# A change to a kernel

A Trainium2 kernel in Tile. Each change is traced through the code before it is run; then its result is given, and at the end why.

## The inputs

From the reference program:

~~~python
D_MODEL = 2048
BATCH = 1
SEQ = 512
DEPTH = 1
HEAD_DIM = 128
D_MIX = D_MODEL
FOX_HEADS = 8
NSA_HEADS = 8
NSA_KV_HEADS = 2
NSA_GROUP = NSA_HEADS // NSA_KV_HEADS
CMP_LEN = 32
CMP_STRIDE = 16
CMP_HIDDEN = 2 * HEAD_DIM
SLC_LEN = 64
SLC_TOPK = 16
WINDOW = 512
Q_BLOCK = 128
D_FF = ((8 * D_MODEL // 3 + 255) // 256) * 256
ROPE_THETA = 10000.0
NORM_EPS = 1e-6
MASK_VALUE = -1e30
SEL_BONUS = 1e6
D_IN = (3 * FOX_HEADS * HEAD_DIM + FOX_HEADS + NSA_HEADS * HEAD_DIM
        + 6 * NSA_KV_HEADS * HEAD_DIM + 3 * NSA_HEADS)
kernel_name = "hymba_fox_nsa_adaln_block"
_drawn_inputs = setup_inputs
def setup_inputs(seed: int = 0) -> dict:
    key = jax.random.key(seed)
    ks = jax.random.split(key, 24)
    f32 = jnp.float32
    nrm = lambda k, shape, s: jax.random.normal(k, shape, f32) * s
    L = DEPTH
    x = jax.random.normal(ks[0], (BATCH, SEQ, D_MODEL), f32)
    c = jax.random.normal(ks[1], (BATCH, D_MODEL), f32)
    offset = jax.random.randint(ks[2], (BATCH, 1), 0, 1024, dtype=jnp.int32)
    positions = offset + jnp.arange(SEQ, dtype=jnp.int32)[None, :]
    return {
        "x": x,
        "c": c,
        "positions": positions,
        "w_ada": nrm(ks[3], (L, D_MODEL, 6 * D_MODEL), 0.5 * D_MODEL ** -0.5),
        "b_ada": nrm(ks[4], (L, 6 * D_MODEL), 0.02),
        "norm_attn": 1.0 + nrm(ks[5], (L, D_MODEL), 0.02),
        "norm_ffn": 1.0 + nrm(ks[6], (L, D_MODEL), 0.02),
        "w_in": nrm(ks[7], (L, D_MODEL, D_IN), D_MODEL ** -0.5),
        "b_fgate": 2.0 + nrm(ks[8], (L, FOX_HEADS), 0.5),
        "cmp_pos": nrm(ks[9], (L, CMP_LEN, HEAD_DIM), 0.02),
        "w_kc1": nrm(ks[10], (L, CMP_LEN * HEAD_DIM, CMP_HIDDEN), (CMP_LEN * HEAD_DIM) ** -0.5),
        "w_kc2": nrm(ks[11], (L, CMP_HIDDEN, HEAD_DIM), CMP_HIDDEN ** -0.5),
        "w_vc1": nrm(ks[12], (L, CMP_LEN * HEAD_DIM, CMP_HIDDEN), (CMP_LEN * HEAD_DIM) ** -0.5),
        "w_vc2": nrm(ks[13], (L, CMP_HIDDEN, HEAD_DIM), CMP_HIDDEN ** -0.5),
        "beta_fox": 1.0 + nrm(ks[14], (L, FOX_HEADS * HEAD_DIM), 0.02),
        "beta_nsa": 1.0 + nrm(ks[15], (L, NSA_HEADS * HEAD_DIM), 0.02),
        "w_out": nrm(ks[16], (L, D_MIX, D_MODEL), D_MIX ** -0.5),
        "w_gate": nrm(ks[17], (L, D_MODEL, D_FF), D_MODEL ** -0.5),
        "w_up": nrm(ks[18], (L, D_MODEL, D_FF), D_MODEL ** -0.5),
        "w_down": nrm(ks[19], (L, D_FF, D_MODEL), D_FF ** -0.5),
        "final_norm": 1.0 + nrm(ks[20], (D_MODEL,), 0.02),
    }
def setup_inputs(seed=0):
    import zlib
    import numpy as np
    out = dict(_drawn_inputs(seed))
    spreads = {}
    factors = {'norm_attn': 8.0,
     'norm_ffn': 8.0,
     'cmp_pos': 8.0,
     'beta_fox': 8.0,
     'beta_nsa': 8.0,
     'final_norm': 2.878}
    for name, (base, spread) in spreads.items():
        noise = np.random.default_rng([zlib.crc32(name.encode()), seed]).standard_normal(out[name].shape)
        drawn = base * np.exp(spread * noise) if base else spread * noise
        out[name] = __import__('jax').numpy.asarray(drawn.astype(out[name].dtype))
    for name, factor in factors.items():
        out[name] = (out[name] * factor).astype(out[name].dtype)
    return out
~~~

## The kernel

This version passes the check below. Parts that the changes do not touch are left out, as marked.

~~~python
from contextlib import ExitStack
import numpy as np
import concourse.bass as bass
import concourse.tile as tile
from concourse import mybir
from concourse._compat import with_exitstack
F32 = mybir.dt.float32
F32R = mybir.dt.float32r
I32 = mybir.dt.int32
AF = mybir.ActivationFunctionType
OP = mybir.AluOpType
AX = mybir.AxisListType
P = 128
T = 512
NT = T // P
D = 2048
ND = D // P
DFF = 5632
HD = 128
FH = 8
NH = 8
EPS = 1e-6
ADW = 8
LAG = 2
LAGS = (3, 4, 5), (2, 3, 4)
R_C, R_D, R_F, R_V = 1.0, 1.2, 1.0, 0.6
SCALE = HD ** -0.5
NCMP = 31
C_QF, C_KF, C_VF, C_FL = 0, 1024, 2048, 3072
C_QN, C_KC, C_VC = 3080, 4104, 4360
C_KS, C_VS, C_KW, C_VW, C_GN = 4616, 4872, 5128, 5384, 5640
D_IN = 5664
MAGIC = 12582912.0
TWO_PI = 6.283185307179586
PI_C = 3.1415925
GC = 0.7978845608028654
K_ID, K_FRQ, K_NEG, K_ONE = 0, 128, 129, 257
K_TRI, K_CM, K_CN = 258, 770, 898
K_ALL = 1026
# ... lines 40 to 56 left out
def _pi_parts():
    out, rest = [], TWO_PI
    for _ in range(3):
        e = 2.0 ** (np.floor(np.log2(rest)) - 7)
        v = np.floor(rest / e) * e
        out.append(float(v))
        rest -= v
    out.append(float(np.float32(rest)))
    return out
@with_exitstack
def hymba_block(ctx: ExitStack, tc: tile.TileContext, x, c, positions, w_ada, b_ada, norm_attn,
# ... lines 68 to 74 left out
    def pool(stack, name, bufs=1, **kw):
        return stack.enter_context(tc.tile_pool(name=name, bufs=bufs, **kw))
    con = pool(ctx, "con")
# ... lines 78 to 82 left out
    def uid(s):
        n_uid[0] += 1
        return f"{s}_{n_uid[0]}"
    SETS = {"mm": 4, "s": 3, "o": 1}
    BANKS_A = ["mm"] * 4
    BANKS_B = ["s", "s", "s", "o"]
    ctx.enter_context(tc.manual_schedule(engines={mybir.EngineType.SP}))
    def bank(tag, shape=(P, T)):
        return ps.tile(list(shape), F32, tag=tag, name=uid("ps" + tag), bufs=SETS[tag])
    def split_ap(t):
        return t.bitcast(F32)
    cs = con.tile([P, K_TRI], F32, name="cs")
# ... lines 95 to 97 left out
    ident_r = con.tile([P, P], F32R, name="ident_r")
    mneg_r = con.tile([P, P], F32R, name="mneg_r")
    st = ExitStack()
    early = pool(st, "early")
    st.enter_context(tc.manual_schedule())
    crow = early.tile([P, ND], F32, name="crow")
    nc.sync.dma_start(crow, c[0].rearrange("(p j) -> p j", j=ND))
    xtok = {}
    for t in range(NT):
        for g in range(2):
            xt = early.tile([P, D // 2], F32, tag="adw", name=uid("xtok"), bufs=ADW)
            nc.sync.dma_start(xt, x[t * P:(t + 1) * P, g * 1024:(g + 1) * 1024])
            xtok[t, g] = xt
    rows1 = early.tile([P, P], F32, name="rows1")
# ... lines 112 to 114 left out
    rows2 = early.tile([64, P], F32, name="rows2")
# ... lines 116 to 119 left out
    posi = early.tile([P, T], I32, name="posi")
    nc.gpsimd.dma_start(posi, positions.to_broadcast([P, T]))
    bfg = con.tile([P, FH], F32, name="bfg")
    nc.gpsimd.dma_start(bfg, b_fgate.to_broadcast([P, FH]))
    sl = con.tile([P, ND], F32, name="sl")
    se = con.tile([P, ND], F32, name="se")
# ... lines 126 to 129 left out
    def rstd_of(ssum, n, name):
        v = con.tile([P, NT], F32, name=name)
        r = con.tile([P, NT], F32, name=name + "r")
        s = con.tile([P, NT], F32, name=name + "s")
        nc.vector.tensor_scalar(v, ssum, 1.0 / n, EPS, op0=OP.mult, op1=OP.add)
        nc.scalar.activation(s, v, AF.Sqrt)
        nc.vector.tensor_scalar(v, v, -0.5, None, op0=OP.mult)
        nc.vector.reciprocal(r, s)
        nc.vector.tensor_tensor(s, r, r, op=OP.mult)
        nc.vector.tensor_tensor(s, s, v, op=OP.mult)
        nc.vector.scalar_tensor_tensor(r, s, 1.5, r, op0=OP.add, op1=OP.mult)
        return r
    def rows_of(r, tag, name):
        b = bank(tag)
        for t in range(NT):
            nc.tensor.matmul(b[:, t * P:(t + 1) * P], r[:, t:t + 1].to_broadcast([P, P]), ident,
                             start=True, stop=True)
        s = con.tile([P, T], F32, tag="rbc", name=uid(name), bufs=1)
        nc.scalar.copy(s, b)
        return s
    ssq = con.tile([P, NT], F32, name="ssq")
    ssq4 = early.tile([P, NT, 4], F32, name="ssq4")
    xT = early.tile([P, ND, T], F32, name="xT")
    tags = BANKS_A + BANKS_B
    for t in range(NT):
        for g in range(4):
            src = xtok[t, g // 2][:, g % 2 * T:(g % 2 + 1) * T]
# ... lines 157 to 160 left out
            junk = early.tile([P, T], F32, tag="mt", name=uid("junk"), bufs=2)
# ... lines 162 to 164 left out
            else:
                nc.vector.scalar_tensor_tensor(junk, src, 1.0, src, op0=OP.mult, op1=OP.mult,
                                               accum_out=ssq4[:, t, g:g + 1])
                nc.scalar.copy(dst, b)
    nc.vector.tensor_reduce(ssq, ssq4, axis=AX.X, op=OP.add)
    vec = con.tile([P, P + 64], F32, name="vec")
    b = bank("s")
    nc.tensor.transpose(b[:, 0:P], rows1, ident)
    nc.vector.tensor_copy(vec[:, 0:P], b[:, 0:P])
    b = bank("s")
    nc.tensor.transpose(b[:, 0:64], rows2, ident[0:64, 0:64])
    nc.vector.tensor_copy(vec[:, P:], b[:, 0:64])
    b_mod = vec[:, 0:96]
    n_attn, n_ffn = vec[:, 96:112], vec[:, 112:128]
    beta = vec[:, 128:144]
    fin = vec[:, 144:160]
    posT = vec[:, 160:192]
    rstd1 = rows_of(rstd_of(ssq, D, "rs1"), "mm", "rbc1")
    mod = con.tile([P, 96], F32, name="mod")
    def load_w(parts, ct, nk=2, extra=None, src=None, width=T, bufs=3):
        halves = fetch_w(parts, ct, nk, extra, src, width, bufs)
        return halves()
    def fetch_w(parts, ct, nk=2, extra=None, src=None, width=T, bufs=3):
        pl = src or wts
        wr = pl.tile([P, nk, width], F32, tag="wr", name=uid("wr"), bufs=bufs)
        w = 0
        for part, n in parts:
            nc.sync.dma_start(wr[:, :, w:w + n], part(ct * nk * P, nk))
            w += n
        def halves(lo=nc.vector):
            wh = pl.tile([P, nk, width], F32R, tag="wh", name=uid("wh"), bufs=2)
            wl = pl.tile([P, nk, width], F32R, tag="wl", name=uid("wl"), bufs=2)
            todo = [(slice(0, w), wr[:, :, 0:w])]
            if extra is not None:
                e = extra[:, ct * nk:(ct + 1) * nk, :]
                todo.append((slice(w, w + e.shape[2]), e))
            for s, v in todo:
                nc.scalar.copy(wh[:, :, s], v)
                lo.tensor_tensor(wl[:, :, s], v, split_ap(wh)[:, :, s], op=OP.subtract)
            return wh, wl
        return halves
    def cols(wd, c0, n):
        def f(r0, nk):
            return wd[r0:r0 + nk * P, c0:c0 + n].rearrange("(k p) n -> p k n", p=P)
        return (f, n)
    def cols2(wd, c0, step, cnt, n):
        return [cols(wd, c0 + i * step, n) for i in range(cnt)]
    def mm_ws(dst, wh, wl, k, w0, ah, al, first, last):
        w = slice(w0, w0 + P)
        nc.tensor.matmul(dst, wh[:, k, w], ah, start=first, stop=False)
        nc.tensor.matmul(dst, wh[:, k, w], al, start=False, stop=False)
        nc.tensor.matmul(dst, wl[:, k, w], ah, start=False, stop=last)
    def mm_as(dst, wh, wl, ah, al, first, last, **kw):
        nc.tensor.matmul(dst, ah, wh, start=first, stop=False, **kw)
        nc.tensor.matmul(dst, al, wh, start=False, stop=False, **kw)
        nc.tensor.matmul(dst, ah, wl, start=False, stop=last, **kw)
    def gemm(parts, a, nchunk, outs, extra=None, order=None, n_ada=0, n_cmp=0, n_att=0, k0=0, k1=None,
             hook=None):
        order = list(range(nchunk)) if order is None else order
        for ct in range(k0 // 2, (nchunk if k1 is None else k1) // 2):
            wh, wl = load_w(parts, order[2 * ct] // 2, extra=extra)
            pump(side_ada, n_ada)
            pump(side_cmp, n_cmp)
            pieces = [x for o in outs for x in bank_pieces(o)]
            for n, piece in enumerate(pieces):
                for k in range(2):
                    i = ct * 2 + k
                    piece(wh, wl, k, a[order[i]], i == 0, i == nchunk - 1)
                if 2 * n + 2 in (len(pieces) - len(pieces) % 2, 2 * len(pieces)):
                    att.run(n_att)
            if hook is not None:
                hook(ct)
    def bank_pieces(out):
        kind, w0, n, b = out
        def ws(wh, wl, k, ahl, first, last):
            mm_ws(b, wh, wl, k, w0, *ahl, first, last)
        def tok(t):
            ts = slice(t * P, (t + 1) * P)
            def f(wh, wl, k, ahl, first, last):
                ah, al = ahl[0][:, ts], ahl[1][:, ts]
                if kind == "as":
                    mm_as(b[t][:, 0:n], wh[:, k, w0:w0 + n], wl[:, k, w0:w0 + n], ah, al, first, last)
                else:
                    pick = [v[:, k, 0:3 * P].rearrange("p (a b) -> p a b", b=P)[:, 0::2, :]
                            if kind == "as02" else v[:, k, w0:w0 + n] for v in (wh, wl)]
                    mm_as(b[t // 2][:, t % 2, :], pick[0], pick[1], ah, al,
                          first and t % 2 == 0, last, skip_group_check=True)
            return f
        return [ws] if kind == "ws" else [tok(t) for t in range(NT)]
    class Attention:
        def __init__(self):
            self.queue, self.wait, self.pv, self.credit = [], [], None, 0.0
        def step(self):
            if self.pv is not None:
                self.pv()
                self.pv = None
            if len(self.wait) >= LAG or (self.wait and not self.queue):
                it = self.wait.pop(0)
                it[1]()
                self.pv = it[2]
            if self.queue:
                it = self.queue.pop(0)
                it[0]()
                self.wait.append(it)
        def busy(self):
            return bool(self.queue or self.wait or self.pv)
        def run(self, n):
            self.credit += n
            while self.credit >= 1:
                self.credit -= 1
                if self.busy():
                    self.step()
        def drain(self):
            while self.busy():
                self.step()
    att = Attention()
    side_ada, side_cmp = [], []
    def pump(side, n):
        while n and side:
            try:
                next(side[0])
                n -= 1
            except StopIteration:
                side.pop(0)
    def ada_block(pl, sec, j, width, nj, raw, tag, bufs, pe=False):
        acc = pl.tile([P, width], F32, tag="acc", name=uid("acc"), bufs=2048 // (4 * width))
        c0 = sec * D + j * width
        src = w_ada[:, c0:c0 + width].rearrange("(p q) n -> p q n", q=ND)
        n = width // P
        b = bank("mm") if pe else None
        fresh, opened = True, False
        for q0 in range(0, ND, nj):
            wr = raw.tile([P, nj, width], F32, tag=tag, name=uid("ad"), bufs=bufs)
            nc.sync.dma_start(wr, src[:, q0:q0 + nj, :])
            for q in range(nj):
                s = sl[:, q0 + q:q0 + q + 1]
                if pe and q % 2:
                    for i in range(n):
                        nc.tensor.matmul(b[:, i:i + 1], wr[:, q, i * P:(i + 1) * P], s,
                                         start=not opened, stop=False, skip_group_check=True)
                        opened = True
                elif fresh:
                    nc.vector.tensor_scalar(acc, wr[:, q, :], s, None, op0=OP.mult)
                    fresh = False
                else:
                    nc.vector.scalar_tensor_tensor(acc, wr[:, q, :], s, acc, op0=OP.mult, op1=OP.add)
            yield
        b = b or bank("mm" if pe else "s")
        for i in range(n):
            nc.tensor.matmul(b[:, i:i + 1], acc[:, i * P:(i + 1) * P], one_col, start=not opened, stop=True,
                             skip_group_check=True)
        m0 = sec * ND + j * n
        nc.vector.tensor_tensor(mod[:, m0:m0 + n], b[:, 0:n], b_mod[:, m0:m0 + n], op=OP.add)
    a_vec = con.tile([P, 2, ND], F32, name="a_vec")
    def scale_vec(which, i0, n):
        s0 = (1 if which == 0 else 4) * ND + i0
        nv = n_attn if which == 0 else n_ffn
        nc.vector.scalar_tensor_tensor(a_vec[:, which, i0:i0 + n], mod[:, s0:s0 + n], 1.0,
                                       nv[:, i0:i0 + n], op0=OP.add, op1=OP.mult)
    def act_tile(name, i):
        h = act.tile([P, T], F32R, tag="ah", name=uid(name + "h"), bufs=ND)
        l = act.tile([P, T], F32R, tag="al", name=uid(name + "l"), bufs=ND)
        return h, l
    def modulate(which, i, src, rb, pl):
        return modulate_b(*modulate_a(which, i, src, rb, pl))
    def modulate_a(which, i, src, rb, pl):
        sh = mod[:, (0 if which == 0 else 3) * ND + i:(0 if which == 0 else 3) * ND + i + 1]
        t = pl.tile([P, T], F32, tag="mt", name=uid("mt"), bufs=2)
        nc.vector.scalar_tensor_tensor(t, src, a_vec[:, which, i:i + 1], rb, op0=OP.mult, op1=OP.mult)
        h, l = act_tile("u", i)
        nc.scalar.activation(h, t, AF.Identity, bias=sh)
        return h, l, t, sh
    def modulate_b(h, l, t, sh):
        nc.vector.scalar_tensor_tensor(l, t, sh, split_ap(h), op0=OP.add, op1=OP.subtract)
        return h, l
    cosT = sinT = None
    def tables():
# ... lines 342 to 346 left out
        cosT = con.tile([P, T], F32, tag="cos", name="cosT")
        sinT = con.tile([P, T], F32, tag="sin", name="sinT")
        ang = early.tile([P, T], F32, name="ang")
# ... lines 350 to 353 left out
        for dst, turn in ((sinT, 0.0), (cosT, 0.25)):
            kk = early.tile([P, T], F32, tag="kk", name=uid("kk"))
# ... lines 356 to 380 left out
    NJ = ND // 2
    def w_pair(j):
        return (fetch_w(p_s0, j), fetch_w(p_s1, j, src=early, width=3 * P, bufs=2)) if j < NJ else None
    def units(j, halves):
        out = []
        for (wh, wl), outs in zip(halves, (o_s0, o_s1)):
            out += [[(wh, wl, k, o) for o in outs] for k in range(2)]
        if j == NJ - 1:
            out = out[2:] + out[:2]
        return [x for part in out for x in part]
    xsp = dram.tile([ND, P, T], F32, name="xsp")
    SLOTS = 8 * NJ
    def due(step, what):
        for n in range(7, SLOTS, 8):
            if step == n + LAGS[n == SLOTS - 1][what]:
                return n
    def on_dve(n):
        return n % 2 == 0
    tiles, accs, accs2, sums, halves, fetched, todo = {}, {}, {}, {}, {}, {}, []
    extra_work = tables()
    step = 0
    while step < SLOTS + 6 or todo:
        j, r = divmod(step, 8)
        if j < NJ:
            sec, q0 = (1, 0)[r // 4], 4 * (r % 4)
            tiles[step] = early.tile([P, 4, 256], F32, tag="adw", name=uid("ad"), bufs=ADW)
# ... lines 407 to 411 left out
        if 0 <= n < SLOTS:
            key, q0 = n // 4, 4 * (n % 4)
            if q0 == 0:
                accs[key] = early.tile([P, 256], F32, tag="acc", name=uid("acc"), bufs=4)
# ... lines 416 to 422 left out
            for q in (2,) if on_dve(n) else (2, 3):
                sc1 = sl[:, q0 + q:q0 + q + 1]
                if q0 + q == 2:
                    accs2[key] = early.tile([P, 256], F32, tag="acc2", name=uid("acc2"), bufs=4)
                    nc.scalar.activation(accs2[key], tiles[n][:, q, :], AF.Copy, scale=sc1)
                else:
                    tm = early.tile([P, 256], F32, tag="tm", name=uid("tm"), bufs=2)
# ... lines 430 to 470 left out
    at = ExitStack()
    pa = pool(at, "pa")
    pb = pool(at, "pb")
    ca = pa.tile([P, K_ALL - K_CM], F32, name="ca")
    nc.sync.dma_start(ca, cst[:, K_CM:])
    cmask, cneg = ca[:, 0:P], ca[:, P:]
    def sc_tile(name):
        return pa.tile([P, T], F32, tag="sc", name=uid(name), bufs=5)
    def pair(tag, bufs, name, shape=(P, T)):
        return (pa.tile(list(shape), F32R, tag=tag + "h", name=uid(name + "h"), bufs=bufs),
                pa.tile(list(shape), F32R, tag=tag + "l", name=uid(name + "l"), bufs=bufs))
    def roped(src, dst, scale, ct, snt, n):
        sw = sc_tile("sw")[:, 0:n]
        r = sc_tile("r")[:, 0:n]
        nc.scalar.activation(sw[0:64], src[64:128], AF.Copy, scale=scale)
        nc.scalar.activation(sw[64:128], src[0:64], AF.Copy, scale=scale)
        nc.vector.scalar_tensor_tensor(r, src, scale, ct, op0=OP.mult, op1=OP.mult)
        nc.gpsimd.tensor_tensor(sw, sw, snt, op=OP.mult)
        nc.gpsimd.tensor_tensor(r, r, sw, op=OP.add)
        h, l = dst
        nc.scalar.copy(h, r)
        nc.vector.tensor_tensor(l, r, split_ap(h), op=OP.subtract)
    def evac_pair(src, dst, scale=None):
        h, l = dst
        if scale is None:
            nc.scalar.copy(h, src)
            nc.vector.tensor_tensor(l, src, split_ap(h), op=OP.subtract)
        else:
            nc.scalar.activation(h, src, AF.Copy, scale=scale)
            nc.vector.scalar_tensor_tensor(l, src, scale, split_ap(h), op0=OP.mult, op1=OP.subtract)
    qn = {}
    kn = {}
# ... lines 503 to 505 left out
    def v_tiles():
        return (pb.tile([P, NT, 256], F32R, tag="vh", name=uid("vh"), bufs=2),
                pb.tile([P, NT, 256], F32R, tag="vl", name=uid("vl"), bufs=2))
    def v_banks():
        return [bank("mm", (P, 2, 256)) for _ in range(2)]
    def v_evac(bks):
        vt = v_tiles()
        for i in range(2):
            evac_pair(bks[i], (vt[0][:, 2 * i:2 * i + 2, :], vt[1][:, 2 * i:2 * i + 2, :]))
        return vt
    def q_tmp(name):
        return pa.tile([P, T], F32, tag="qh", name=uid(name), bufs=6)
    kch = pa.tile([P, 2, 32], F32R, name="kch")
    kcl = pa.tile([P, 2, 32], F32R, name="kcl")
    vch = pa.tile([P, 2, P], F32R, name="vch")
    vcl = pa.tile([P, 2, P], F32R, name="vcl")
    def compress(which, w1, w2d):
        A = pb.tile([P, 2, 16, 2, 32], F32, tag="pt" + "hl"[which], name=uid("cA"), bufs=1)
        for g in range(2):
            for s in range(2):
                nc.vector.tensor_tensor(
                    A[:, s, :, g, :], S0[2 * which + g].rearrange("p (b l) -> p l b", l=16),
                    posT[:, 16 * s:16 * s + 16].unsqueeze(2).to_broadcast([P, 16, 32]), op=OP.add)
        yield
        hb = [bank("s", (P, 2, NCMP)) for _ in range(2)]
        for l0 in range(0, 32, 2):
            wr = pa.tile([P, 2, 256], F32, tag="ql", name=uid("w1"), bufs=6)
            nc.sync.dma_start(wr, w1[l0 * P:(l0 + 2) * P, :].rearrange("(l p) n -> p l n", p=P))
            for l in range(l0, l0 + 2):
                s = l // 16
                for m in range(2):
                    nc.tensor.matmul(hb[m], wr[:, l - l0, m * P:(m + 1) * P],
                                     A[:, s, l % 16, :, s:s + NCMP], start=l == 0, stop=l == 31)
            yield
        w2 = q_tmp("w2")[:, 0:2 * P].rearrange("p (m n) -> p m n", n=P)
        nc.sync.dma_start(w2, w2d.rearrange("(m p) n -> p m n", p=P))
        ht = pa.tile([P, 2, 2, 32], F32, name=f"ht{which}")
        nc.vector.memset(ht, 0.0)
        for m in range(2):
            g1 = pa.tile([P, 2, NCMP], F32, tag="g1", name=uid("g1"))
            g2 = pa.tile([P, 2, NCMP], F32, tag="g2", name=uid("g2"))
            nc.scalar.copy(g1, hb[m])
            nc.vector.tensor_tensor(g2, g1, g1, op=OP.mult)
            nc.vector.tensor_scalar(g2, g2, 0.044715 * GC, GC, op0=OP.mult, op1=OP.add)
            nc.vector.tensor_tensor(g2, g2, g1, op=OP.mult)
            nc.scalar.activation(g2, g2, AF.Tanh)
            nc.vector.tensor_scalar(g2, g2, 1.0, 0.5, op0=OP.add, op1=OP.mult)
            nc.vector.tensor_tensor(ht[:, m, :, 0:NCMP], g1, g2, op=OP.mult)
        yield
        if which == 0:
            b = bank("s", (P, 2, 32))
            for m in range(2):
                nc.tensor.matmul(b, w2[:, m, :], ht[:, m], start=m == 0, stop=m == 1)
            sw = pa.tile([P, 2, 32], F32, name="kcsw")
            kr = pa.tile([P, 2, 32], F32, name="kcr")
            nc.vector.memset(kr, 0.0)
            nc.scalar.copy(sw[0:64], b[64:128])
            nc.scalar.copy(sw[64:128], b[0:64])
            for g in range(2):
                nc.vector.tensor_tensor(kr[:, g, 0:NCMP], b[:, g, 0:NCMP], cosT[:, 31::16], op=OP.mult)
                nc.vector.tensor_tensor(sw[:, g, 0:NCMP], sw[:, g, 0:NCMP], sinT[:, 31::16], op=OP.mult)
                nc.vector.tensor_tensor(kr[:, g, 0:NCMP], kr[:, g, 0:NCMP], sw[:, g, 0:NCMP], op=OP.add)
            nc.scalar.copy(kch, kr)
            nc.vector.tensor_tensor(kcl, kr, split_ap(kch), op=OP.subtract)
        else:
            for g in range(2):
                b = bank("s", (P, P))
                for m in range(2):
                    hr = pa.tile([P, 4, 32], F32, tag="hr", name=uid("hr"), bufs=1)
                    nc.vector.tensor_copy(hr, ht[:, m, g:g + 1, :].to_broadcast([P, 4, 32]))
                    nc.tensor.matmul(b, hr.rearrange("p a b -> p (a b)"), w2[:, m, :],
                                     start=m == 0, stop=m == 1)
                evac_pair(b, (vch[:, g, :], vcl[:, g, :]))
        yield
    side_cmp.append(compress(0, w_kc1, w_kc2))
    side_cmp.append(compress(1, w_vc1, w_vc2))
    wsm = q_tmp("wsm").rearrange("p (k n) -> p k n", n=32)
    nc.sync.dma_start(wsm[:, :, 0:8], w_in[:, C_FL:C_FL + 8].rearrange("(k p) n -> p k n", p=P))
    nc.sync.dma_start(wsm[:, :, 8:32], w_in[:, C_GN:C_GN + 24].rearrange("(k p) n -> p k n", p=P))
    tri = q_tmp("tri")
    nc.sync.dma_start(tri, cst[:, K_TRI:K_TRI + T])
    bks = [bank("mm", (P, 288)) for _ in range(NT)]
    gemm(cols2(w_in, C_VS, 512, 2, P), u, ND, [("as", 0, 288, bks)], extra=wsm, n_cmp=2)
    zsm = pa.tile([P, NT, 32], F32, name="zsm")
    vn = {0: v_tiles()}
    for t in range(NT):
        nc.scalar.copy(zsm[:, t, :], bks[t][:, 256:288])
        evac_pair(bks[t][:, 0:256], (vn[0][0][:, t, :], vn[0][1][:, t, :]))
    lf = pa.tile([P, NT, 8], F32, name="lf")
    la = pa.tile([P, NT, 8], F32, name="la")
    lb = pa.tile([P, NT, 8], F32, name="lb")
# ... lines 597 to 600 left out
    nc.vector.tensor_scalar(lb, lf, 0.0, None, op0=OP.min)
    nc.vector.tensor_tensor(lf, lb, la, op=OP.subtract)
    gate = pa.tile([P, NT, 24], F32, name="gate")
    nc.scalar.activation(gate, zsm[:, :, 8:32], AF.Exp, scale=-1.0)
# ... lines 605 to 610 left out
    cumd = dram.tile([8, 4, T], F32, name="cumd")
    cum = [pa.tile([8, T], F32R, tag="sc", name=f"cum{i}", bufs=5) for i in range(4)]
    nc.scalar.copy(cum[0], b[0:8, :])
    nc.vector.tensor_tensor(cum[1], b[0:8, :], split_ap(cum[0]), op=OP.subtract)
    for i in range(2):
        nc.vector.tensor_scalar(cum[2 + i], split_ap(cum[i]), -1.0, None, op0=OP.mult)
    for i in range(4):
        nc.gpsimd.dma_start(cumd[:, i, :], split_ap(cum[i]))
    side_ada.extend(ada_block(pa, sec, j, 512, 2, wts, "wr", 3) for sec in (2, 3, 4) for j in range(4))
    def z_qn(g, **kw):
        Z = [bank("mm") for _ in range(4)]
        gemm([cols(w_in, C_QN + 512 * g, 512)], u, ND, [("ws", i * P, P, Z[i]) for i in range(4)], **kw)
        for i in range(4):
            qn[4 * g + i] = pair("q", 6, "qn")
            roped(Z[i], qn[4 * g + i], SCALE, cosT, sinT, T)
    z_qn(0, n_cmp=3, n_ada=1)
    pump(side_cmp, 1000)
    osp = dram.tile([FH + NH, P, T], F32, name="osp")
    osum = {}
    of = {}
    def branch_items(qp, kp, vp, v0, gcol, bias, pv_done, obank, first, pre=None):
        box = {}
        def score(t):
            def f():
                n = (t + 1) * P
                qs = slice(t * P, n)
                s = bank("s")[:, 0:n]
                nc.tensor.matmul(s, qp[0][:, qs], kp[0][:, 0:n], start=True, stop=False)
                nc.tensor.matmul(s, qp[0][:, qs], kp[1][:, 0:n], start=False, stop=False)
                nc.tensor.matmul(s, qp[1][:, qs], kp[0][:, 0:n], start=False, stop=False)
                if bias is not None:
                    L, R, r0 = bias
                    nc.tensor.matmul(s, L[r0:r0 + 4, qs], R[r0:r0 + 4, 0:n], start=False, stop=False)
                nc.tensor.matmul(s[:, qs], ident_r, mneg_r, start=False, stop=True)
                mx = pa.tile([P, 1], F32, tag="mx", name=uid("mx"), bufs=4)
                ls = pa.tile([P, 1], F32, tag="ls", name=uid("ls"), bufs=4)
                nc.vector.tensor_reduce(mx, s, axis=AX.X, op=OP.max, negate=True)
                p = sc_tile("p")[:, 0:n]
                nc.scalar.activation(p, s, AF.Exp, bias=mx, accum_out=ls)
                nc.vector.reciprocal(ls, ls)
                if gcol is not None:
                    nc.vector.tensor_tensor(ls, ls, gate[:, t, gcol:gcol + 1], op=OP.mult)
                nc.vector.tensor_scalar(p, p, ls, None, op0=OP.mult)
                box["p", t] = p
            return f
        def flip(t):
            def f():
                if t == 0:
                    box["h"] = pb.tile([P, NT, T], F32R, tag="pth", name=uid("pth"), bufs=1)
                    box["l"] = pb.tile([P, NT, T], F32R, tag="ptl", name=uid("ptl"), bufs=1)
                qs = slice(t * P, (t + 1) * P)
                tb = bank("s", (P, NT, P))
                for k in range(t + 1):
                    nc.tensor.transpose(tb[:, k, :], box["p", t][:, k * P:(k + 1) * P], ident)
                nc.scalar.copy(box["h"][:, 0:t + 1, qs], tb[:, 0:t + 1, :])
                nc.vector.tensor_tensor(box["l"][:, 0:t + 1, qs], tb[:, 0:t + 1, :],
                                        split_ap(box["h"])[:, 0:t + 1, qs], op=OP.subtract)
            return f
        def pv():
            if first:
                obank["o"] = bank("o")
                if pre is not None:
                    pre(obank["o"])
            for k in range(NT):
                vh, vl = vp[0][:, k, v0:v0 + P], vp[1][:, k, v0:v0 + P]
                o = obank["o"][:, k * P:]
                nc.tensor.matmul(o, vh, box["h"][:, k, k * P:], start=first and pre is None and k == 0,
                                 stop=False)
                nc.tensor.matmul(o, vh, box["l"][:, k, k * P:], start=False, stop=False)
                nc.tensor.matmul(o, vl, box["h"][:, k, k * P:], start=False,
                                 stop=pv_done is not None and k == NT - 1)
            if pv_done is not None:
                pv_done(obank["o"])
        return [(score(t), flip(t), pv if t == NT - 1 else None) for t in range(NT)]
    def head_out(grp, h):
        def f(ob):
            keep = grp == 0 and h >= FH - 2
            o = pb.tile([P, T], F32, tag="of", name=uid("of"), bufs=2) if keep else sc_tile("o")
            nc.scalar.copy(o, ob)
            if not keep:
                nc.scalar.dma_start(osp[8 * grp + h], o)
            of[h] = o
            if h == 0:
                osum[grp] = [pa.tile([P, T], F32, tag="osum", name=f"osum{grp}")]
                nc.scalar.activation(osum[grp][0], ob, AF.Square)
                return
            sq = sc_tile("sq")
            nc.scalar.activation(sq, ob, AF.Square)
            if keep and h == FH - 1:
                osum[grp].append(sq)
            else:
                nc.gpsimd.tensor_tensor(osum[grp][0], osum[grp][0], sq, op=OP.add)
        return f
    def sum_rstd(tiles, n, tag, name):
        b = bank(tag)
        for i, a in enumerate(tiles):
            for t in range(NT):
                nc.tensor.matmul(b[:, t:t + 1], a[:, t * P:(t + 1) * P], one_col, start=i == 0 and t == 0,
                                 stop=i == len(tiles) - 1, skip_group_check=True)
        return rstd_of(b[:, 0:NT], n, name)
    def nsa_items(g):
        box = {}
        def score(t):
            def f():
                qs = slice(t * P, (t + 1) * P)
                sb = bank("s", (P, 4, 32))
                for i in range(4):
                    q = qn[4 * g + i]
                    nc.tensor.matmul(sb[:, i, :], q[0][:, qs], kch[:, g, :], start=True, stop=False)
                    nc.tensor.matmul(sb[:, i, :], q[0][:, qs], kcl[:, g, :], start=False, stop=False)
                    nc.tensor.matmul(sb[:, i, :], q[1][:, qs], kch[:, g, :], start=False, stop=True)
                p = sc_tile("pc")[:, 0:P].rearrange("p (h b) -> p h b", b=32)
                mneg = cneg[:, 32 * t:32 * t + 32][:, None, :].to_broadcast([P, 4, 32])
                mone = cmask[:, 32 * t:32 * t + 32][:, None, :].to_broadcast([P, 4, 32])
                nc.vector.tensor_tensor(p, sb, mneg, op=OP.add)
                m4 = pa.tile([P, 4], F32, tag="m4", name=uid("m4"), bufs=2)
                nc.vector.tensor_reduce(m4, p, axis=AX.X, op=OP.max)
                nc.vector.tensor_tensor(p, p, m4.unsqueeze(2).to_broadcast([P, 4, 32]), op=OP.subtract)
                nc.scalar.activation(p, p, AF.Exp)
                nc.vector.tensor_tensor(p, p, mone, op=OP.mult)
                nc.vector.tensor_reduce(m4, p, axis=AX.X, op=OP.add)
                nc.vector.tensor_scalar(m4, m4, 1e-30, None, op0=OP.max)
                nc.vector.reciprocal(m4, m4)
                nc.vector.tensor_tensor(m4, m4, gate[:, t, 12 * g:12 * g + 12:3], op=OP.mult)
                nc.vector.tensor_tensor(p, p, m4.unsqueeze(2).to_broadcast([P, 4, 32]), op=OP.mult)
                box["p", t] = p
            return f
        def flip(t):
            def f():
                if t == 0:
                    box["c"] = pair("k", 6, "pc")
                qs = slice(t * P, (t + 1) * P)
                tb = bank("s", (P, P))
                nc.tensor.transpose(tb, box["p", t].rearrange("p h b -> p (h b)"), ident)
                evac_pair(tb, (box["c"][0][:, qs], box["c"][1][:, qs]))
            return f
        items = [(score(t), flip(t), None) for t in range(NT)]
        def cmp_pv(i):
            def f(ob):
                r = slice(32 * i, 32 * i + 32)
                pch, pcl = box["c"]
                nc.tensor.matmul(ob, vch[r, g, :], pch[r, :], start=True, stop=False)
                nc.tensor.matmul(ob, vch[r, g, :], pcl[r, :], start=False, stop=False)
                nc.tensor.matmul(ob, vcl[r, g, :], pch[r, :], start=False, stop=False)
            return f
        for i in range(4):
            h = 4 * g + i
            ob = {}
            items += branch_items(qn[h], kn["s", g], vn[g], 0, 3 * h + 1, None, None, ob, True, cmp_pv(i))
            items += branch_items(qn[h], kn["w", g], vn[g], P, 3 * h + 2, None, head_out(1, h), ob, False)
        return items
    att.queue += nsa_items(0)
    bks = v_banks()
    bkk = bank("mm")
    gemm(cols2(w_in, C_VS + P, 256, 3, P), u, ND, [("ws", P, P, bkk), ("as02", 0, 2 * P, bks)],
         n_ada=1, n_att=R_C)
# ... lines 767 to 770 left out
    att.queue += nsa_items(1)
    rs_n = {}
    L = R = None
    y = {}
    def mix_chunk(src, i, rb):
        nc.vector.scalar_tensor_tensor(src, src, beta[:, i:i + 1], rb, op0=OP.mult, op1=OP.mult)
        h, l = act_tile("y", i)
        nc.scalar.copy(h, src)
        eng = nc.gpsimd if i % 2 else nc.vector
        eng.tensor_tensor(l, src, split_ap(h), op=OP.subtract)
        y[i] = (h, l)
    def reload(i):
        o = sc_tile("or")
        nc.sync.dma_start(o, osp[i])
        return o
    def mix_nsa():
        while "r" not in rs_n:
            yield
        rb = rows_of(rs_n["r"], "s", "rbn")
        yield
        for h in range(NH):
            mix_chunk(reload(8 + h), 8 + h, rb)
            yield
    side_mix = [mix_nsa()]
    def mix_hook(ct):
        if ct >= 1:
            pump(side_mix, 1 if ct == 1 else 2)
    for pr in range(4):
        Z = [bank("mm") for _ in range(4)]
# ... lines 800 to 802 left out
        for i in range(2):
            q = pair("q", 6, "qf")
            evac_pair(Z[i], q, SCALE)
            k = pair("k", 6, "kf")
            evac_pair(Z[2 + i], k)
            qk.append((q, k))
        bks = v_banks()
        gemm([cols(w_in, C_VF + 256 * pr, 256)], u, ND, [("as2", 0, 256, bks)], n_ada=1, n_att=R_V,
             hook=mix_hook if pr == 3 else None)
        vf = v_evac(bks)
        if pr % 2 == 0:
            L = con.tile([P, T], F32R, tag="cos", name=uid("L"))
            R = con.tile([P, T], F32R, tag="sin", name=uid("R"))
            nc.vector.memset(split_ap(L), 1.0)
            nc.vector.memset(split_ap(R), 1.0)
            for i in range(4):
                h = 2 * pr + i
                nc.gpsimd.dma_start(split_ap(L)[32 * i:32 * i + 2, :], cumd[h, 0:2, :])
                nc.gpsimd.dma_start(split_ap(R)[32 * i + 2:32 * i + 4, :], cumd[h, 2:4, :])
        if pr == 0:
            att.queue.append((lambda: None,
                              lambda: rs_n.update(r=sum_rstd(osum[1], NH * HD, "s", "rsn")), None))
        for i in range(2):
            h = 2 * pr + i
            att.queue += branch_items(qk[i][0], qk[i][1], vf, i * P, None, (L, R, 32 * (h % 4)),
                                      head_out(0, h), {}, True)
    while "r" not in rs_n:
        att.step()
    pump(side_mix, 1000)
    def out_group(i0, n, tags):
        Z = [bank(t) for t in tags[:n]]
        return [cols(w_out, i0 * P, n * P)], y, ND, [("ws", m * P, P, Z[m]) for m in range(n)]
    order = list(range(8, 16)) + [6, 7, 0, 1, 2, 3, 4, 5]
    g0 = out_group(0, 4, BANKS_A)
    gemm(*g0, order=order, n_ada=2, n_att=1.25, k1=8)
    att.drain()
    rb = rows_of(sum_rstd(osum[0], FH * HD, "o", "rsf"), "o", "rbf")
    fox = order[8:]
    def fox_hook(ct):
        for h in fox[2 * ct:2 * ct + 2]:
            mix_chunk(of[h] if h >= FH - 2 else reload(h), h, rb)
    g1 = out_group(4, 2, BANKS_B)
    gemm(*g1, order=order, n_ada=1, k1=8, hook=fox_hook)
    pump(side_ada, 1000)
    at.close()
    ft = ExitStack()
    pf = pool(ft, "pf")
    hT = [pf.tile([P, T], F32, name=f"hT{i}") for i in range(ND)]
    def add_sq(src, i, acc, name):
        if i == 0:
            acc.append(pf.tile([P, T], F32, tag="osum", name=name))
            nc.scalar.activation(acc[0], src, AF.Square)
            return
        sq = pf.tile([P, T], F32, tag="sq", name=uid("sq"), bufs=3)
        nc.scalar.activation(sq, src, AF.Square)
        if i < ND - 2:
            nc.gpsimd.tensor_tensor(acc[0], acc[0], sq, op=OP.add)
        else:
            acc.append(sq)
    def res_add(i0, Z, sec, acc, name):
        for m in range(len(Z)):
            i = i0 + m
            nc.vector.scalar_tensor_tensor(hT[i], Z[m], mod[:, sec * ND + i:sec * ND + i + 1], hT[i],
                                           op0=OP.mult, op1=OP.add)
            if acc is not None:
                add_sq(hT[i], i, acc, name)
    hsum = []
    for i0, n, g in ((0, 4, g0), (4, 2, g1), (6, 4, BANKS_A), (10, 4, BANKS_B), (14, 2, BANKS_A)):
        k0 = 8 if i0 < 6 else 0
        if i0 >= 6:
            g = out_group(i0, n, g)
        def x_hook(ct):
            if ct == k0 // 2 + 2:
                for i in range(i0, i0 + n):
                    nc.sync.dma_start(hT[i], xsp[i])
        gemm(*g, order=order, k0=k0, hook=x_hook)
        res_add(i0, [o[3] for o in g[3]], 2, hsum, "hsum")
    scale_vec(1, 0, ND)
    rb = rows_of(sum_rstd(hsum, D, "mm", "rs2"), "mm", "rb2")
    u2 = [modulate(1, i, hT[i], rb, pf) for i in range(ND)]
    side_ada.extend(ada_block(pf, 5, j, 512, 2, wts, "wr", 3) for j in range(4))
    phases = [range(0, 3), range(3, 6), range(6, 9), range(9, 11)]
    fsum = []
    which = [0]
    def banks4():
        which[0] ^= 1
        return [bank(t) for t in (BANKS_A if which[0] else BANKS_B)]
    for ph in phases:
        a = []
        for g in ph:
            G = banks4()
            gemm([cols(w_gate, 512 * g, 512)], u2, ND, [("ws", m * P, P, G[m]) for m in range(4)], n_ada=1)
            sg = []
            for m in range(4):
                s = pf.tile([P, T], F32, tag="sg", name=uid("sg"), bufs=5)
                nc.scalar.activation(s, G[m], AF.Silu)
                sg.append(s)
            U = banks4()
            gemm([cols(w_up, 512 * g, 512)], u2, ND, [("ws", m * P, P, U[m]) for m in range(4)], n_ada=1)
            for m in range(4):
                nc.vector.tensor_tensor(sg[m], sg[m], U[m], op=OP.mult)
                h = pf.tile([P, T], F32R, tag="fh", name=uid("fh"), bufs=12)
                l = pf.tile([P, T], F32R, tag="fl", name=uid("fl"), bufs=12)
                nc.scalar.copy(h, sg[m])
                nc.vector.tensor_tensor(l, sg[m], split_ap(h), op=OP.subtract)
                a.append((h, l))
        nk = 4 * len(ph)
        for g in range(4):
            Z = banks4()
            gemm([cols(w_down[512 * ph[0]:], 512 * g, 512)], a, nk,
                 [("ws", m * P, P, Z[m]) for m in range(4)])
            res_add(4 * g, Z, 5, fsum if ph is phases[-1] else None, "fsum")
    rf = sum_rstd(fsum, D, "mm", "rs3")
    for i in range(ND):
        nc.scalar.activation(hT[i], hT[i], AF.Copy, scale=fin[:, i:i + 1])
    for t in range(NT):
        for g in range(4):
# ... lines 920 to 922 left out
            ot = pf.tile([P, T], F32, tag="sg", name=uid("ot"), bufs=5)
# ... lines 924 to 929 left out
_INS = ["x", "c", "positions", "w_ada", "b_ada", "norm_attn", "norm_ffn", "w_in", "b_fgate", "cmp_pos",
        "w_kc1", "w_kc2", "w_vc1", "w_vc2", "beta_fox", "beta_nsa", "w_out", "w_gate", "w_up", "w_down",
        "final_norm"]
def kernel(**inputs):
# ... lines 934 to 937 left out
    for name in _INS + ["cst"]:
        a = _constants() if name == "cst" else np.ascontiguousarray(inputs[name])
        arrays[f"in_{name}_dram"] = a
        args.append(nc.dram_tensor(f"in_{name}_dram", a.shape, mybir.dt.from_np(a.dtype),
                                   kind="ExternalInput").ap())
    args.append(nc.dram_tensor("out_0_dram", (1, T, D), F32, kind="ExternalOutput").ap())
# ... lines 944 to 948 left out
~~~

## The check

Each version is built for the chip and then run in the instruction-level simulator with its race detector on. The run must end, and the outputs must be finite and agree with the reference within bounds. A version can fail by a data race, a semaphore race, a deadlock, NaN or inf, wrong values, a read of memory that it has not written, or a refusal by the build. The simulator fills memory that was never written with NaN and refuses most reads of bytes that still belong to an earlier tile. Tile gives a tile its slot at its first write; tiles of one tag take their slots in the order in which the code first writes them, while other ready work may be reordered; a deadlock over slots is found when the kernel is built.

## Change 1, to the kernel above

~~~diff
--- before.py
+++ after.py
@@ -139,12 +139,11 @@
         nc.vector.tensor_tensor(s, s, v, op=OP.mult)
         nc.vector.scalar_tensor_tensor(r, s, 1.5, r, op0=OP.add, op1=OP.mult)
         return r
-    def rows_of(r, tag, name):
+    def rows_of(r, tag, s):
         b = bank(tag)
         for t in range(NT):
             nc.tensor.matmul(b[:, t * P:(t + 1) * P], r[:, t:t + 1].to_broadcast([P, P]), ident,
                              start=True, stop=True)
-        s = con.tile([P, T], F32, tag="rbc", name=uid(name), bufs=1)
         nc.scalar.copy(s, b)
         return s
     ssq = con.tile([P, NT], F32, name="ssq")
@@ -179,8 +178,9 @@
     beta = vec[:, 128:144]
     fin = vec[:, 144:160]
     posT = vec[:, 160:192]
-    rstd1 = rows_of(rstd_of(ssq, D, "rs1"), "mm", "rbc1")
+    rstd1 = rows_of(rstd_of(ssq, D, "rs1"), "mm", early.tile([P, T], F32, name="rstd1"))
     mod = con.tile([P, 96], F32, name="mod")
+    spare, n_split = [], [0]
     def load_w(parts, ct, nk=2, extra=None, src=None, width=T, bufs=3):
         halves = fetch_w(parts, ct, nk, extra, src, width, bufs)
         return halves()
@@ -192,8 +192,13 @@
             nc.sync.dma_start(wr[:, :, w:w + n], part(ct * nk * P, nk))
             w += n
         def halves(lo=nc.vector):
-            wh = pl.tile([P, nk, width], F32R, tag="wh", name=uid("wh"), bufs=2)
-            wl = pl.tile([P, nk, width], F32R, tag="wl", name=uid("wl"), bufs=2)
+            n_split[0] += 1
+            if spare and n_split[0] % 3 == 0:
+                both = spare[0].tile([P, 2, nk, width], F32R, tag="wx", name=uid("wx"), bufs=1)
+                wh, wl = both[:, 0], both[:, 1]
+            else:
+                wh = pl.tile([P, nk, width], F32R, tag="wh", name=uid("wh"), bufs=2)
+                wl = pl.tile([P, nk, width], F32R, tag="wl", name=uid("wl"), bufs=2)
             todo = [(slice(0, w), wr[:, :, 0:w])]
             if extra is not None:
                 e = extra[:, ct * nk:(ct + 1) * nk, :]
@@ -520,7 +525,7 @@
     vch = pa.tile([P, 2, P], F32R, name="vch")
     vcl = pa.tile([P, 2, P], F32R, name="vcl")
     def compress(which, w1, w2d):
-        A = pb.tile([P, 2, 16, 2, 32], F32, tag="pt" + "hl"[which], name=uid("cA"), bufs=1)
+        A = pb.tile([P, 2, 16, 2, 32], F32, tag="wx", name=uid("cA"), bufs=1)
         for g in range(2):
             for s in range(2):
                 nc.vector.tensor_tensor(
@@ -625,9 +630,9 @@
             roped(Z[i], qn[4 * g + i], SCALE, cosT, sinT, T)
     z_qn(0, n_cmp=3, n_ada=1)
     pump(side_cmp, 1000)
+    spare.append(pb)
     osp = dram.tile([FH + NH, P, T], F32, name="osp")
     osum = {}
-    of = {}
     def branch_items(qp, kp, vp, v0, gcol, bias, pv_done, obank, first, pre=None):
         box = {}
         def score(t):
@@ -656,47 +661,39 @@
         def flip(t):
             def f():
                 if t == 0:
-                    box["h"] = pb.tile([P, NT, T], F32R, tag="pth", name=uid("pth"), bufs=1)
-                    box["l"] = pb.tile([P, NT, T], F32R, tag="ptl", name=uid("ptl"), bufs=1)
-                qs = slice(t * P, (t + 1) * P)
+                    for c in "hl":
+                        box[c] = pb.tile([P, 3 * NT + 1, P], F32R, tag="pt" + c, name=uid("pt"), bufs=1)
                 tb = bank("s", (P, NT, P))
                 for k in range(t + 1):
                     nc.tensor.transpose(tb[:, k, :], box["p", t][:, k * P:(k + 1) * P], ident)
-                nc.scalar.copy(box["h"][:, 0:t + 1, qs], tb[:, 0:t + 1, :])
-                nc.vector.tensor_tensor(box["l"][:, 0:t + 1, qs], tb[:, 0:t + 1, :],
-                                        split_ap(box["h"])[:, 0:t + 1, qs], op=OP.subtract)
+                evac_pair(tb[:, 0:t + 1, :], [box[c][:, t:4 * t + 1:3, :] for c in "hl"])
             return f
         def pv():
             if first:
                 obank["o"] = bank("o")
                 if pre is not None:
                     pre(obank["o"])
-            for k in range(NT):
-                vh, vl = vp[0][:, k, v0:v0 + P], vp[1][:, k, v0:v0 + P]
-                o = obank["o"][:, k * P:]
-                nc.tensor.matmul(o, vh, box["h"][:, k, k * P:], start=first and pre is None and k == 0,
-                                 stop=False)
-                nc.tensor.matmul(o, vh, box["l"][:, k, k * P:], start=False, stop=False)
-                nc.tensor.matmul(o, vl, box["h"][:, k, k * P:], start=False,
-                                 stop=pv_done is not None and k == NT - 1)
+            n = 3 * NT
+            for i, (vi, pi, k) in enumerate([(vi, 0, k) for k in range(NT) for vi in range(2)]
+                                            + [(0, 1, k) for k in range(NT)]):
+                nc.tensor.matmul(obank["o"][:, k * P:], vp[vi][:, k, v0:v0 + P],
+                                 box["hl"[pi]][:, 4 * k:3 * k + NT, :], start=first and pre is None and i == 0,
+                                 stop=pv_done is not None and i == n - 1)
             if pv_done is not None:
                 pv_done(obank["o"])
         return [(score(t), flip(t), pv if t == NT - 1 else None) for t in range(NT)]
     def head_out(grp, h):
         def f(ob):
-            keep = grp == 0 and h >= FH - 2
-            o = pb.tile([P, T], F32, tag="of", name=uid("of"), bufs=2) if keep else sc_tile("o")
+            o = sc_tile("o")
             nc.scalar.copy(o, ob)
-            if not keep:
-                nc.scalar.dma_start(osp[8 * grp + h], o)
-            of[h] = o
+            nc.scalar.dma_start(osp[8 * grp + h], o)
             if h == 0:
                 osum[grp] = [pa.tile([P, T], F32, tag="osum", name=f"osum{grp}")]
                 nc.scalar.activation(osum[grp][0], ob, AF.Square)
                 return
             sq = sc_tile("sq")
             nc.scalar.activation(sq, ob, AF.Square)
-            if keep and h == FH - 1:
+            if grp == 0 and h == FH - 1:
                 osum[grp].append(sq)
             else:
                 nc.gpsimd.tensor_tensor(osum[grp][0], osum[grp][0], sq, op=OP.add)
@@ -786,7 +783,7 @@
     def mix_nsa():
         while "r" not in rs_n:
             yield
-        rb = rows_of(rs_n["r"], "s", "rbn")
+        rb = rows_of(rs_n["r"], "s", q_tmp("rbn"))
         yield
         for h in range(NH):
             mix_chunk(reload(8 + h), 8 + h, rb)
@@ -832,18 +829,19 @@
     def out_group(i0, n, tags):
         Z = [bank(t) for t in tags[:n]]
         return [cols(w_out, i0 * P, n * P)], y, ND, [("ws", m * P, P, Z[m]) for m in range(n)]
-    order = list(range(8, 16)) + [6, 7, 0, 1, 2, 3, 4, 5]
+    order = list(range(8, 16)) + list(range(8))
     g0 = out_group(0, 4, BANKS_A)
     gemm(*g0, order=order, n_ada=2, n_att=1.25, k1=8)
     att.drain()
-    rb = rows_of(sum_rstd(osum[0], FH * HD, "o", "rsf"), "o", "rbf")
+    rb = rows_of(sum_rstd(osum[0], FH * HD, "o", "rsf"), "o", q_tmp("rbf"))
     fox = order[8:]
     def fox_hook(ct):
         for h in fox[2 * ct:2 * ct + 2]:
-            mix_chunk(of[h] if h >= FH - 2 else reload(h), h, rb)
+            mix_chunk(reload(h), h, rb)
     g1 = out_group(4, 2, BANKS_B)
     gemm(*g1, order=order, n_ada=1, k1=8, hook=fox_hook)
     pump(side_ada, 1000)
+    spare.clear()
     at.close()
     ft = ExitStack()
     pf = pool(ft, "pf")
@@ -878,7 +876,7 @@
         gemm(*g, order=order, k0=k0, hook=x_hook)
         res_add(i0, [o[3] for o in g[3]], 2, hsum, "hsum")
     scale_vec(1, 0, ND)
-    rb = rows_of(sum_rstd(hsum, D, "mm", "rs2"), "mm", "rb2")
+    rb = rows_of(sum_rstd(hsum, D, "mm", "rs2"), "mm", pf.tile([P, T], F32, tag="osum", name="rb2"))
     u2 = [modulate(1, i, hT[i], rb, pf) for i in range(ND)]
     side_ada.extend(ada_block(pf, 5, j, 512, 2, wts, "wr", 3) for j in range(4))
     phases = [range(0, 3), range(3, 6), range(6, 9), range(9, 11)]
~~~

### Trace

1. Hunks in order.
 - `rows_of` takes its destination `s`; the `con` tag `rbc` (2 KiB) goes.
 - `rstd1` becomes an `early` tile; `spare` and `n_split` appear.
 - `halves` takes every third split from `pb`, tag `wx`, as one [P,2,2,512] tile.
 - `compress` puts `A` in tag `wx`, bufs=1, for both generators.
 - `spare.append(pb)` follows the compress pump; `of` goes.
 - `flip` and `pv` pack the transposed probabilities into 13 blocks of 128 columns, tags `pth`/`ptl`, and `pv` reorders its matmuls.
 - `head_out` stores every head to `osp`; `rbn` and `rbf` use `q_tmp` (tag `qh`, 6 slots).
 - `order` ends in 0..7; `fox_hook` always reloads; `spare.clear()` precedes `at.close()`.
 - `rb2` uses `pf` tag `osum`.

2. Does the packed index collide or leave the tile? The write is `box[c][:, t:4 * t + 1:3, :]`. For t=0 it gives block 0; t=1 gives 1,4; t=2 gives 2,5,8; t=3 gives 3,6,9,12. Block (k,t) is therefore 3k+t. The shape is 3*4+1=13, so block 12 is the last legal one. The ten written blocks are distinct.

3. Does `pv` read only written blocks? `4 * k:3 * k + NT` gives 0..3, 4..6, 8..9, 12 for k=0..3. These are 3k+t for t=k..3, all written in step 2. Blocks 7, 10 and 11 are never written and never read. Output columns `k * P:` number 512, 384, 256 and 128, matching 4, 3, 2 and 1 blocks.

4. Are the operand forms legal? The moving operand is now [P,n,128] against a two-dimensional output. `as02` already pairs a [P,2,128] moving view with `b[t // 2][:, t % 2, :]`, 256 columns flat. At most 512 fp32 columns fill one bank, the limit in the Trainium skill's PSUM page. The evacuation counts agree: `tb[:, 0:t + 1, :]` has t+1 blocks and the stepped slice also has t+1. ScalarE writes the F32R high part, and VectorE takes just one PSUM input, `tb`.

5. Is the accumulation the same sum? The list has 8 entries (vh·h and vl·h for four k) and then 4 of vh·l, so 12 = `n`. Entry 0 is k=0, full width, and carries start when there is no `pre`; it clears the bank's bits and overwrites all 512 columns. With `pre`, `cmp_pv` opens on the whole `ob`. Entry 11 is vh·l for k=3 and stops where `pv_done` is given. The second NSA branch has `first` False and adds. Every product occurs once, so only rounding order changes.

6. Can the single `pth`/`ptl` slot stall? `step` runs the pending `pv` before the next item's flip. A new branch's flip(0) thus comes after the old branch's `pv` in code order, and its write waits only on earlier matmuls.

7. Can `A` in one `wx` slot deadlock or be overwritten? `pump` works on `side[0]` until StopIteration, so `A` of generator 1 is first written after generator 0's matmul l=31 is emitted. Those reads do not depend on anything of generator 1, so the wait is satisfiable. `spare` fills only after `pump(side_cmp, 1000)`, so no split takes `wx` while an `A` is still to be read in the code.

8. Are the `wx` splits sound? `both[:, 0]` and `both[:, 1]` are each [P,2,512], the shape of the old tiles. `wh` is written by ScalarE, then `wl` by VectorE from `wr` and `wh`, then both are read. The slot comes round three splits later and waits for matmuls already issued. All gemms while `spare` is set use width 512 and nk=2 without `extra`. `spare.clear()` comes after the last gemm inside `at`, so no later split uses the closed pool.

9. Can `rbn` wait for a `qh` slot held by queries not yet scored? Each eight-`ct` gemm gives 2 `att.run` calls per ct, hence 16 per gemm. The C gemm gives 16 steps. Even crediting the later gemms that are partly hidden as nothing is not needed to bound the end: the known V gemms give 9.6 each, and the constants suggest 19.2 for `R_D` and 16 for `R_F`. On those rates, nsa 0, nsa 1 and the r item (73 items) finish near step 75, in pr=1's first gemm. Heads 0,1 then finish before pr=1 ends, heads 2,3 within pr=2, and heads 4,5 (8 items, about 11 steps) in pr=3's first gemm.

10. The gemm lines at 800 to 802 are left out, so those rates are unconfirmed. On them, only heads 6 and 7 hold `qh` slots at pr=3's V gemm, and `rbn` gets one of four free slots. `rbf` comes after `att.drain()`, when every query's reads have been issued. No later query pair exists to queue behind either tile.

11. Does removing `of` lose heads 6 and 7? `nc.scalar.dma_start(osp[8 * grp + h], o)` is now unconditional, so every `osp[h]` is written before `reload(h)`, and the DRAM tile orders the read. The DMA page of the Trainium skill says a dependent DMA needs the earlier completion semaphore; `osp` is a tracked tile, so that wait is generated. `sq` of head 7 is still appended for `grp == 0 and h == FH - 1`, and `sum_rstd` reads it before the reloads.

12. Does the new order match the weights? `order[2 * ct] // 2` gives 4..7, then 0..3, and `a[order[i]]` gives heads 8..15, then 0..7. `fox_hook` at ct=0..3 makes y 0,1 through 6,7. The second halves of g0 and g1 start at k0=8 afterwards, so every `y` exists.

13. `sc` has 5 slots. Heads 6 and 7 now take an `o` there, released by their stores. At the drain only head 7's `sq` persists, and it is released by `sum_rstd`. Reloads then find slots.

14. Is `rb2` in `osum` safe? `hsum[0]` is last read by the `sum_rstd` matmuls, issued before the copy into `rb2`. `rb2` is last read in `modulate`; `fsum` writes the tag only in the last phase. The waits point backwards.

15. `rstd1`'s consumers are in lines left out, but `modulate(0, ...)` works on `xT`, itself in `early`, so it shares that lifetime.

16. Space per partition. In the early phase, con −2048 and early +2048 give 0. In the attention phase, `pb` was 16384+16384+4096=36864 and is now 16384+13312+8192=37888, +1024; con gives −2048, so net −1024. The `pf` phase falls by 2048.

17. Weighing: no step ends in a fault. The riskiest new access is `pv`'s packed read, closed by the writes at 3k+t in `t:4 * t + 1:3`. The residual risk is slot pressure on `qh` under hidden rates. The forecast is a pass.

Verdict before the run: it passes the check (chance of passing: 90 in 100).

### Result

The version passed the check.

## Why change 1 passed

A near version deadlocked:

~~~text
DeadlockException: Deadlock detected!
Tile rbn_7669 (needed by I-7675, InstTensorCopy from kernel.py::147) is waiting for a slot of tag 'osum' of pool 'pa' (bufs=1); all of that tag's slots are held by osum0_6062.
Tile or_1460_7812 (needed by I-7813, InstDMACopy from kernel.py::781) is waiting for a slot of tag 'sc' of pool 'pa' (bufs=5); all of that tag's slots are held by or_1438_7710, or_1441_7717, or_1447_7757, or_1450_7764, or_1457_7805.
If the tiles on a line above must be live at the same time, raise bufs= for their tag or give some of them another tag.
  line 942, in kernel: with tile.TileContext(nc) as tc:
~~~

From that version to this one:

~~~diff
--- before.py
+++ after.py
@@ -784,5 +784,5 @@
         while "r" not in rs_n:
             yield
-        rb = rows_of(rs_n["r"], "s", pa.tile([P, T], F32, tag="osum", name="rbn"))
+        rb = rows_of(rs_n["r"], "s", q_tmp("rbn"))
         yield
         for h in range(NH):
@@ -834,5 +834,5 @@
     gemm(*g0, order=order, n_ada=2, n_att=1.25, k1=8)
     att.drain()
-    rb = rows_of(sum_rstd(osum[0], FH * HD, "o", "rsf"), "o", pa.tile([P, T], F32, tag="osum", name="rbf"))
+    rb = rows_of(sum_rstd(osum[0], FH * HD, "o", "rsf"), "o", q_tmp("rbf"))
     fox = order[8:]
     def fox_hook(ct):
~~~

The most fragile spot is where the NSA row scale `rbn` gets its slot. `mix_hook` pumps `mix_nsa` during the V gemm of `pr == 3`, before the items of heads 6 and 7 are queued. `osum0` is then still live: later `head_out` calls add into it, and its last read is `sum_rstd(osum[0], ...)` after `att.drain()`.

The near version put `rbn` in that one-slot `osum` tag. Its message shows `rbn_7669` waiting on `osum0_6062`, and `or_1460_7812` waiting on five `or` tiles in `sc`. Those tiles are freed only by `mix_chunk`, which reads `rb`. The likely closing edge, not named in the message, is that the later heads' `o` and `sq` need `sc` slots before `osum0` can finish.

`q_tmp("rbn")` breaks this. It takes tag `qh` with 6 slots. By the count of steps 9 and 10, only the queries of heads 6 and 7 hold slots there at that point, so `rbn` takes a free slot and waits for no holder whose last read comes after its own readers. The rule is code plus message: a tile's slot must not depend on a holder whose last read needs work queued behind the tile's own readers. `rbf` is written after `osum[0]` is read, so its move is not what the message blames.

On a chip. No chip run of this version is shown, and a pass in the simulator leaves that open.

The trace in hindsight. Steps 9 and 10 decided it: they asked which tiles hold `qh` when `rbn` is first written, and the near version's deadlock is about that same tile. The recount agrees: 36 items per NSA group, so 73 with the `r` item; 16 steps per eight-`ct` gemm at rate 1, 9.6 at 0.6; two query tiles held out of six. Step 13 looked at `sc` from the drain on, not at the reloads before it. Steps 9 and 10 rest on left-out gemm calls, as step 10 says; step 8's claim about every gemm does too. The pass settles that doubt for slots at build and in the simulator. The packed index 3k+t and the byte sums also recount correctly.

To carry over. When a temporary moves to another tag, list that tag's live holders at its first write and find each one's last read; a one-slot tag deadlocks if that read needs work queued behind the temporary's own readers.
